# A change to a kernel

A Trainium2 kernel in Tile. Each change is traced through the code before it is run; then its result is given, and at the end why.

## The inputs

From the reference program:

~~~python
D_MODEL = 1024
BATCH = 1
SEQ = 512
DEPTH = 1
N_Q_HEADS = 16
N_KV_HEADS = 2
HEAD_DIM = 64
Q_PER_KV = N_Q_HEADS // N_KV_HEADS
WINDOW = 128
BLOCK = 128
ROPE_THETA = 500000.0
ROPE_DIM = HEAD_DIM // 4
ATTN_W = N_Q_HEADS * HEAD_DIM
KV_W = N_KV_HEADS * HEAD_DIM
CONV_CH = D_MODEL
CONV_WIDTH = 31
D_FF = 2816
PLE_DIM = 256
EPS = 1e-6
NEG_INF = -1e30
SPLIT_SIZES = (ATTN_W, KV_W, KV_W, 2 * CONV_CH, 2 * D_MODEL)
D_IN = sum(SPLIT_SIZES)
CHUNK = 64
MIX_WIDTH = D_MODEL
POOL_WIDTH = MIX_WIDTH // 2
POOL_WINDOWS = (2, 4, 8, 16)
POOL_GROUPS = len(POOL_WINDOWS)
POOL_GROUP_DIM = POOL_WIDTH // POOL_GROUPS
DN_WIDTH = MIX_WIDTH - POOL_WIDTH
DN_HEADS = 4
DN_HEAD_DIM = DN_WIDTH // DN_HEADS
CONV_K = 4
IN_COLS = POOL_WIDTH + 4 * DN_WIDTH + 2 * DN_HEADS
MEM_LEN = 256
XA_HEADS = 4
XA_HEAD_DIM = D_MODEL // XA_HEADS
D_FF_2 = 4 * D_MODEL
_drawn_inputs = setup_inputs
def setup_inputs(seed=0):
    out = dict(first_inputs(seed))
    for name, value in second_inputs(seed + 1).items():
        if name != "x":
            out[name + "_2"] = value
    return out
def setup_inputs(seed=0):
    import zlib
    import numpy as np
    out = dict(_drawn_inputs(seed))
    spreads = {}
    factors = {'q_norm': 8.0,
     'k_norm': 8.0,
     'sinks': 8.0,
     'dw_b': 4.417,
     'conv_ln_g': 2.899,
     'conv_ln_b': 8.0,
     'ffn2_norm': 2.922,
     'ple_gate_norm': 5.893,
     'a_log_2': 3.201,
     'dt_bias_2': 8.0,
     'dn_out_norm_g_2': 4.824,
     'norm_xattn_g_2': 8.0,
     'mem_norm_g_2': 8.0,
     'norm_mlp_g_2': 7.014}
    for name, (base, spread) in spreads.items():
        noise = np.random.default_rng([zlib.crc32(name.encode()), seed]).standard_normal(out[name].shape)
        drawn = base * np.exp(spread * noise) if base else spread * noise
        out[name] = __import__('jax').numpy.asarray(drawn.astype(out[name].dtype))
    for name, factor in factors.items():
        out[name] = (out[name] * factor).astype(out[name].dtype)
    return out
~~~

## The kernel

This version passes the check below. Parts that the changes do not touch are left out, as marked.

~~~python
import math
from contextlib import ExitStack
import numpy as np
import concourse.bass as bass
import concourse.tile as tile
from concourse import mybir
F32 = mybir.dt.float32
F32R = mybir.dt.float32r
AF = mybir.ActivationFunctionType
ALU = mybir.AluOpType
AX = mybir.AxisListType
P = 128
S = 512
D = 1024
ND = D // P
EPS = 1e-6
# ... lines 17 to 21 left out
    ("norm_mix_g_2", 8), ("pool_scale_2", 4), ("conv_w_2", 48), ("a_log_2", 16), ("dt_bias_2", 16),
    ("dn_out_norm_g_2", 1), ("norm_xattn_g_2", 8), ("mem_norm_g_2", 8), ("norm_mlp_g_2", 8),
    ("final_norm_g_2", 8),
]
VOFF, _o = {}, 0
for _n, _c in VEC_COLS:
    VOFF[_n] = _o
    _o += _c
NVEC = _o
CST_COLS = [
    ("ident", 128), ("ones", 128), ("bd64", 128), ("amask", 512), ("ropec", 512), ("ropes", 512),
    ("half", 2), ("triu", 128), ("gt", 128), ("cnt", 64), ("eps", 1),
]
COFF, _o = {}, 0
for _n, _c in CST_COLS:
# ... lines 37 to 42 stand in the diff
MIX_ORDER += [40, 41]
XA_ORDER = [("w_xk_2", m) for m in range(3)]
for _h in range(4):
    for _m in (2 * _h, 2 * _h + 1):
        XA_ORDER.append(("w_xq_2", _m))
        if 3 + _m < 8:
            XA_ORDER.append(("w_xk_2", 3 + _m))
    XA_ORDER += [("w_xv_2", 2 * _h), ("w_xv_2", 2 * _h + 1)]
def unit_plan():
    plan = []
    def add(name, ids, nb=8):
        for i in ids:
            plan.append((name, i, nb))
    def ffn(tag):
# ... lines 57 to 86 left out
class Kern:
    def __init__(self, ctx, tc, a, out, plan):
# ... lines 89 to 91 left out
        self.pc = pool("cst", bufs=1)
        self.pb = pool("big", bufs=1)
        self.pt = pool("tmp", bufs=1)
        self.pw = pool("wts", bufs=1)
        self.dr = pool("dram", bufs=1, space=bass.MemoryType.DRAM)
        self.ps = pool("psum", bufs=1, space=bass.MemoryType.PSUM)
# ... lines 98 to 100 left out
        self.bg = []
    def nm(self, s):
        self.n += 1
        return f"{s}_{self.n}"
    def big(self, s, dt=F32):
        return self.pb.tile([P, 8, S], dt, tag="b16", name=self.nm(s), bufs=5)
    def c5(self, s, bufs=10):
        return self.pm.tile([P, 542], F32, tag="c5", name=self.nm(s), bufs=bufs)
    def t2(self, s, dt=F32, cols=S, tag="t2", bufs=6):
        pool = self.pm if tag == "qs" else self.pt
        return pool.tile([P, cols], dt, tag=tag, name=self.nm(s), bufs=bufs)
    def mm(self):
        return self.ps.tile([P, S], F32, tag="mm", name=self.nm("mm"), bufs=self.MM)
    def pd(self):
        return self.pq.tile([P, S], F32, tag="pd", name=self.nm("pd"), bufs=self.PD)
    def phase(self, name, pd=4):
        ctx, self.PD = ExitStack(), pd
        self.pm = ctx.enter_context(self.tc.tile_pool(name=name, bufs=1))
        self.pq = ctx.enter_context(self.tc.tile_pool(name=name + "_ps", bufs=1, space=bass.MemoryType.PSUM))
        return ctx
    def sm(self):
        return self.ps.tile([P, S], F32, tag="sm", name=self.nm("sm"), bufs=4 - self.MM)
# ... lines 123 to 125 left out
    def ccol(self, name, lo=0, n=None):
        o = COFF[name] + lo
        n = n if n is not None else dict(CST_COLS)[name]
        return self.cst[:, o:o + n]
    AHEAD_DMA, AHEAD_SPLIT, BOOST, MM = 4, 2, 400, 3
    def w_dma(self, i, parts=1):
# ... lines 132 to 134 left out
        st = self.pw.tile([P, nb * P], F32, tag="wst", name=self.nm("wst"), bufs=2)
        self.staged[i] = st
        n = nb * P // parts
        for p in range(parts):
            self.nc.sync.dma_start(st[:, p * n:p * n + n], self.a[name][idx][:, p * n:p * n + n])
    def w_split(self, i, parts=1):
# ... lines 141 to 144 left out
        st = self.staged[i]
        h = self.pw.tile([P, nb * P], F32R, tag="wh", name=self.nm("wh"), bufs=3)
        l = self.pw.tile([P, nb * P], F32R, tag="wl", name=self.nm("wl"), bufs=3)
        self.split_[i] = (h, l)
        n = nb * P // parts
        for p in range(parts):
            c = slice(p * n, p * n + n)
            r = self.nc.scalar.copy(h[:, c], st[:, c])
            self.nc.vector.tensor_tensor(out=l[:, c], in0=st[:, c], in1=h[:, c].bitcast(F32), op=ALU.subtract)
# ... lines 154 to 159 left out
    def w_get(self, name, idx):
# ... lines 161 to 164 left out
        self.staged.pop(i)
        return self.split_.pop(i)
    def tick(self):
        live = []
        for g in self.bg:
            try:
                next(g)
                live.append(g)
            except StopIteration:
                pass
        self.bg = live
    def drain(self):
        while self.bg:
# ... lines 178 to 180 left out
    def mm3(self, ps, h, l, xh, xl, first, last):
        mm = self.nc.tensor.matmul
        self.last_mm = mm(ps, h, xh, start=first, stop=False)
        mm(ps, h, xl, start=False, stop=False)
        mm(ps, l, xh, start=False, stop=last)
    def unit(self, name, idx, xs, evac, N=S, fill=0, mid=None, ps=None):
        self.mark(f"{name}/{idx}")
        wh, wl = self.w_get(name, idx)
        ps = ps or self.mm()
        nb = len(xs)
        for k, (xh, xl) in enumerate(xs):
            sl = slice(k * P, k * P + P)
# ... lines 193 to 197 left out
        with self.tc.high_priority(offset=self.BOOST):
# ... lines 199 to 219 left out
        for wh, wl, ps, evac in begun:
# ... lines 221 to 233 left out
    def split(self, h, l, src, col=None):
        nc = self.nc
        if col is None:
            nc.scalar.copy(h, src)
            nc.vector.tensor_tensor(out=l, in0=src, in1=h.bitcast(F32), op=ALU.subtract)
        else:
            nc.scalar.activation(h, src, AF.Copy, scale=col)
            nc.vector.scalar_tensor_tensor(out=l, in0=src, scalar=col, in1=h.bitcast(F32),
                                           op0=ALU.mult, op1=ALU.subtract)
    def rsqrt(self, ps, n, out, N=S, after=None):
# ... lines 244 to 249 left out
        nc.scalar.activation(r0, lnv, AF.Exp, scale=-0.5)
# ... lines 251 to 253 left out
    def small(self, s, n=16):
        return self.pm.tile([P, n], F32, tag=s, name=self.nm(s))
    def rsqrt_small(self, v, out, tag, after=None):
        nc = self.nc
        n = v.shape[-1]
        lnv, r0 = (self.small(tag + k, n) for k in ("ln", "r0"))
        ln = nc.scalar.activation(lnv[:], v, AF.Ln)
        if after is not None:
            self.preload("natural_log_exp_and_others", after, ln)
        nc.scalar.activation(r0[:], lnv[:], AF.Exp, scale=-0.5)
        nc.vector.tensor_tensor(out=lnv[:], in0=r0[:], in1=r0[:], op=ALU.mult)
        nc.vector.scalar_tensor_tensor(out=lnv[:], in0=v, scalar=-0.5, in1=lnv[:], op0=ALU.mult, op1=ALU.mult)
        nc.vector.scalar_tensor_tensor(out=out, in0=lnv[:], scalar=1.5, in1=r0[:], op0=ALU.add, op1=ALU.mult)
    def preload(self, table, after, before):
        ld = self.nc.scalar.preload_act_table_set(table)
# ... lines 269 to 275 left out
    def feed(self, acc, x, last, N=S):
        nc = self.nc
        if not acc:
            pool = self.pt if acc is self.acc else self.pm
            acc.append(pool.tile([P, S], F32, tag="ss", name=self.nm("ss"))[:, :N])
# ... lines 281 to 283 left out
        self.last_sq = nc.scalar.square(sq, x)
# ... lines 285 to 287 left out
        ps = ps or self.sm()
        self.nc.tensor.matmul(ps[:, :N], self.ccol("ones"), acc[0], start=True, stop=True)
# ... lines 290 to 309 left out
    def lazy_R(self, acc, **k):
        st = []
# ... lines 312 to 316 left out
    def scaled(self, ps, R, tag="t2", bufs=6, N=S):
# ... lines 318 to 342 left out
    def ffn(self, tag, gnext, early=False):
        nc = self.nc
        ctx, held = self.phase(tag + "p"), []
        getR = self.lazy_R(self.acc)
        xs = self.xs()
        for lo, hi in ((0, 8), (8, 16), (16, 22)):
# ... lines 349 to 375 left out
            hs = [(hh[:, k, :], hl[:, k, :]) for k in range(n)]
# ... lines 377 to 393 left out
        ps = self.pd()
# ... lines 395 to 413 left out
    def q_chain(self, c, ps):
        nc = self.nc
        tt = nc.vector.tensor_tensor
# ... lines 417 to 420 left out
        tt(out=rot[:], in0=src[:], in1=self.rcg, op=ALU.mult)
        tt(out=sh[:], in0=sh[:], in1=self.rsg, op=ALU.mult)
        tt(out=rot[:], in0=rot[:], in1=sh[:], op=ALU.add)
        self.split(self.qh[:, c, :], self.ql[:, c, :], rot[:])
        yield
        ps = self.pd()
        sq = self.t2("sq")
        for n in range(4):
            blk = slice(n * P, n * P + P)
            nc.tensor.transpose(ps[:, blk], src[:, blk], self.ccol("ident"))
        self.last_sq = nc.scalar.square(sq[:], ps[:])
# ... lines 432 to 458 left out
        ps = self.pd()
        for b in range(4):
            nc.tensor.transpose(ps[:, b * P:(b + 1) * P], vT[:, b * P:(b + 1) * P], self.ccol("ident"))
# ... lines 462 to 465 left out
    def attn_a(self, grp, b):
# ... lines 467 to 471 left out
        st = self.pm.tile([P, 20], F32, tag="st", name=self.nm("st"), bufs=3)
        mx, nm, sm, es, rc = (st[:, 4 * i:4 * i + 4] for i in range(5))
        for hf in range(2):
            ps = self.pd()
            for par in range(2):
                qs = (slice(None), 2 * grp + hf, slice(b * P, b * P + P))
                kk = (slice(None), g, par, slice(k0, k0 + 256))
                self.mm3(ps[:, par * 256:par * 256 + 256], self.qh[qs], self.ql[qs],
                         self.kph[kk], self.kpl[kk], True, True)
            for par in range(2):
                j = 2 * hf + par
                nc.vector.tensor_tensor_reduce(
                    out=s[:, j, :], in0=ps[:, par * 256:par * 256 + 256], in1=mask, op0=ALU.add, op1=ALU.max,
                    scale=1.0, scalar=-3.0e38, accum_out=mx[:, j:j + 1])
# ... lines 486 to 490 left out
        for j in range(4):
            nc.scalar.activation(s[:, j, :], s[:, j, :], AF.Exp, bias=nm[:, j:j + 1],
                                 scale=qr[:, j:j + 1], accum_out=sm[:, j:j + 1])
# ... lines 494 to 510 left out
                nc.tensor.transpose(ps[:, j * P:j * P + P], s[:, j, kb * P:kb * P + P], self.ccol("ident"))
# ... lines 512 to 517 left out
        ps = self.sm()
# ... lines 519 to 527 left out
    def attention(self):
        steps = [(grp, b) for grp in range(4) for b in range(4)]
        live = []
        while steps or live:
# ... lines 532 to 537 left out
            live = [e for e in live if e[0] < 3]
# ... lines 539 to 584 left out
        ps = self.pd()
        nc.tensor.matmul(ps[:], self.ccol("ones"), self.s1[:], start=True, stop=True)
# ... lines 587 to 598 left out
        for _ in range(self.LN_WAIT):
            yield
        ps = self.pd()
        nc.tensor.matmul(ps[:], self.ccol("ones"), ss[:], start=True, stop=True)
# ... lines 603 to 620 left out
    def mix(self, gnext):
# ... lines 622 to 626 left out
        self.kph = self.pm.tile([P, 2, 2, S], F32R, tag="kph", name="kph")
        self.kpl = self.pm.tile([P, 2, 2, S], F32R, tag="kpl", name="kpl")
        self.vpad = self.pm.tile([P, 4, 2, 2, P], F32, tag="vpad", name="vpad")
        self.negs = self.small("negs")
# ... lines 631 to 633 left out
        run = lambda g: self.bg.append(g)
# ... lines 635 to 641 left out
        for c in range(ND):
            t = self.t2("tcb", tag="qs", bufs=4)
            def ev_cb(ps):
                z = ps if c else self.scaled(ps, getR())
                nc.scalar.activation(t[:], z[:], AF.Tanh, scale=0.5)
# ... lines 647 to 657 left out
        self.q2, self.q_r = self.small("q2", 64), {}
        self.bg.append(self.attention())
        tgd = self.dr.tile([P, 8, S], F32, tag="tgd", name="tgd")
        for i in MIX_ORDER:
            def ev_gb(ps):
                t = self.t2("gb")
                nc.scalar.activation(t[:], ps[:], AF.Tanh, scale=0.5)
# ... lines 665 to 669 left out
        for m in range(ND):
            self.unit("w_in", 26 + m, xn, lambda ps: nc.scalar.activation(a[:, m, :], ps[:], AF.Tanh, scale=0.5),
                      fill=F[3])
            if m == self.LN_AT:
                self.take((1000, 1000), None)
                self.bg.append(self.layer_norm())
# ... lines 676 to 683 left out
        def ev_c(m):
            def ev(ps):
                tg = self.t2("tg", tag="qs", bufs=4)
                nc.sync.dma_start(tg[:], tgd[:, m, :])
                nc.vector.scalar_tensor_tensor(out=tg[:], in0=tg[:], scalar=1.0, in1=ps[:],
                                               op0=ALU.add, op1=ALU.mult)
                nc.vector.tensor_tensor(out=tg[:], in0=tg[:], in1=a[:, m, :], op=ALU.add)
                self.split(mh[:, m, :], ml[:, m, :], tg[:])
# ... lines 692 to 701 left out
    def ple(self, gnext):
        nc = self.nc
        ctx = self.phase("plep")
        pr = self.pm.tile([P, 2, S], F32, tag="pr", name="pr")
        ph = self.pm.tile([P, 2, S], F32R, tag="ph", name="ph")
        pl = self.pm.tile([P, 2, S], F32R, tag="pl", name="pl")
        nc.sync.dma_start(pr[:], self.a["pT"])
        for k in range(2):
            self.split(ph[:, k, :], pl[:, k, :], pr[:, k, :])
        es, acc, getR = [], [], self.lazy_R(self.acc)
        for m in range(ND):
            def ev(ps):
                e = self.c5("e", 8)[:, :S]
                (nc.vector.tensor_copy if m > 4 else nc.scalar.copy)(e, ps[:])
                self.feed(acc, e, m == ND - 1)
                es.append(e)
            self.unit("ple_proj", m, [(ph[:, k, :], pl[:, k, :]) for k in range(2)], ev)
        getE, xs = self.lazy_R(acc, ps=self.pd()), self.xs()
# ... lines 720 to 735 left out
    def bc(self, col, n):
        return col.rearrange("p (a c) -> p a c", c=1).to_broadcast([P, n, P])
    def msk(self, name):
        return self.ccol(name).rearrange("p (a c) -> p a c", a=1).to_broadcast([P, 4, P])
    def dn(self, s):
        return self.pm.tile([P, 4, P], F32, tag=s, name=self.nm(s), bufs=4)
    def gates(self, bar):
        nc = self.nc
        v, tt = nc.vector, nc.vector.tensor_tensor
        yield
        yield
        ps = self.sm()
        for n in range(4):
            nc.tensor.transpose(ps[:, n * P:(n + 1) * P], bar[:, n * P:(n + 1) * P], self.ccol("ident"))
        pv = ps[:].rearrange("p (n c) -> p n c", n=4)
        v4 = lambda t: t[:].rearrange("p (n h) -> p n h", n=4)
        beta, y, w, e, s2, p = (self.small(k) for k in ("beta", "gy", "gw", "ge", "gs2", "gp"))
        v.tensor_scalar(out=v4(beta), in0=pv[:, :, 0:4], scalar1=-1.0, scalar2=80.0, op0=ALU.mult, op1=ALU.min)
        tt(out=v4(y), in0=pv[:, :, 32:36], in1=self.vcol("dt_bias_2", 0, 16).rearrange("p (n h) -> p n h", n=4),
           op=ALU.add)
        v.scalar_tensor_tensor(out=w[:], in0=y[:], scalar=-1.0, in1=y[:], op0=ALU.mult, op1=ALU.max)
        nc.scalar.activation(e[:], w[:], AF.Exp, scale=-1.0)
        nc.scalar.activation(beta[:], beta[:], AF.Exp)
# ... lines 759 to 762 left out
        tt(out=e[:], in0=e[:], in1=w[:], op=ALU.mult)
        tt(out=s2[:], in0=e[:], in1=e[:], op=ALU.mult)
# ... lines 765 to 770 left out
        nc.scalar.activation(e[:], self.vcol("a_log_2", 0, 16), AF.Exp)
        g = self.small("gg")
        v.scalar_tensor_tensor(out=g[:], in0=y[:], scalar=-1.0, in1=e[:], op0=ALU.mult, op1=ALU.mult)
        yield
        yield
        ps = self.sm()
        nc.tensor.matmul(ps[:, 0:16], self.ccol("triu"), g[:], start=True, stop=True)
        nc.tensor.matmul(ps[:, 16:32], self.ccol("gt"), g[:], start=True, stop=True)
        bg, kd = self.small("gbg"), self.small("gkd")
        nc.scalar.activation(bg[:], ps[:, 0:16], AF.Exp)
        nc.scalar.activation(kd[:], ps[:, 16:32], AF.Exp)
        tt(out=bg[:], in0=bg[:], in1=beta[:], op=ALU.mult)
        self.g_beta, self.g_g, self.g_bg, self.g_kd = beta, g, bg, kd
        self.g_last = self.small("glast")
    def conv4(self, raw, ch, out):
        nc = self.nc
        w = lambda j: self.vcol("conv_w_2", ch * 4 + j, 1)
        nc.scalar.activation(out, raw[:, 3:515], AF.Copy, scale=w(3))
# ... lines 789 to 795 stand in the diff
        sq = self.t2("sq")
        for n in range(4):
            blk = slice(n * P, n * P + P)
            nc.tensor.transpose(ps[:, blk], chunk[:, blk], self.ccol("ident"))
        for n in range(4):
# ... lines 801 to 822 stand in the diff
        kT = lambda h: self.kq[:, h, blk]
        qT = lambda h: self.kq[:, 4 + h, blk]
# ... lines 825 to 858 stand in the diff
        for h in range(4):
# ... lines 860 to 913 stand in the diff
                mm(packed(ps[:, h * H:h * H + H], l), A1[:, h, :], halves(U[:, h, :], l, 1), start=True, stop=True)
            if l < 6:
                nc.gpsimd.memset(A1[:], 0.0)
            u_odd = U[:].rearrange("p h (b two w) -> p (h b) two w", two=2, w=1 << l)[:, :, 1, :]
# ... lines 918 to 929 stand in the diff
            mm(ps[:, hs(h)], U[:, h, :], st["u"][:, h, :], start=True, stop=True)
        nc.scalar.copy(st["u"], r3(ps[:]))
        ps = self.pd()
        for h in range(4):
            mm(ps[:, hs(h)], st["w"][:, h, :], U[:, h, :], start=True, stop=True)
        nc.scalar.activation(st["w"], r3(ps[:]), AF.Copy, scale=-1.0)
        yield
        self.ready.add(n)
    def dn_scan(self, sts):
        nc = self.nc
        mm = nc.tensor.matmul
        r3 = lambda t: t.rearrange("p (h c) -> p h c", h=4)
        hs = lambda h: slice(h * P, h * P + P)
        St = self.pm.tile([P, 4, P], F32, tag="St", name="St")
        for n in range(4):
            while n not in self.ready:
                yield
            st = sts[n]
            u, w, at, kd = st["u"], st["w"], st["at"], st["kd"]
            qg = self.kq[:, 4:8, n * P:n * P + P]
            if n:
                ps = self.pd()
                for h in range(4):
                    mm(ps[:, hs(h)], w[:, h, :], St[:, h, :], start=True, stop=True)
                nc.vector.tensor_tensor(out=u, in0=r3(ps[:]), in1=u, op=ALU.add)
                yield
            if n < 3:
                ps = self.pd()
                for h in range(4):
                    mm(ps[:, hs(h)], kd[:, h, :], u[:, h, :], start=True, stop=True)
            po = self.pd()
            for h in range(4):
                if n:
                    mm(po[:, hs(h)], qg[:, h, :], St[:, h, :], start=True, stop=False)
                mm(po[:, hs(h)], at[:, h, :], u[:, h, :], start=n == 0, stop=True)
            if n == 0:
                nc.vector.tensor_copy(St[:], r3(ps[:]))
            elif n < 3:
                for h in range(4):
                    nc.vector.scalar_tensor_tensor(
                        out=St[:, h, :], in0=St[:, h, :], scalar=self.g_last[:, 4 * n + h:4 * n + h + 1],
                        in1=ps[:, hs(h)], op0=ALU.mult, op1=ALU.add)
            self.bg.append(self.dn_out(n, po))
            yield
    def dn_out(self, n, po):
        nc = self.nc
        hs = lambda h: slice(h * P, h * P + P)
        r3 = lambda t: t.rearrange("p (h c) -> p h c", h=4)
        rq = self.r_q[:, 4 * n:4 * n + 4]
        sc = self.pm.tile([P, 12], F32, tag="osc", name=self.nm("osc"), bufs=2)
        ss, v, r = (sc[:, 4 * i:4 * i + 4] for i in range(3))
        sq = self.t2("sq")
        for h in range(4):
            last = nc.scalar.activation(sq[:, hs(h)], po[:, hs(h)], AF.Square, accum_out=ss[:, h:h + 1])
        nc.vector.tensor_tensor(out=v, in0=ss, in1=rq, op=ALU.mult)
        nc.vector.tensor_tensor(out=v, in0=v, in1=rq, op=ALU.mult)
        nc.vector.tensor_scalar(out=v, in0=v, scalar1=1.0 / P, scalar2=EPS, op0=ALU.mult, op1=ALU.add)
        self.rsqrt_small(v, r, "o", last if n == 0 else None)
        nc.vector.tensor_tensor(out=r, in0=r, in1=rq, op=ALU.mult)
        o = self.t2("o")
        nc.vector.tensor_tensor(out=r3(o[:]), in0=r3(po[:]), in1=self.bc(r, 4), op=ALU.mult)
        yield
        yield
        ps = self.pd()
        for h in range(4):
            nc.tensor.transpose(ps[:, hs(h)], o[:, hs(h)], self.ccol("ident"))
        y = self.t2("y")
        blk = slice(n * P, n * P + P)
        nc.vector.tensor_tensor(out=r3(y[:]), in0=r3(ps[:]), in1=self.vz[:, 4:8, blk], op=ALU.mult)
        self.split(self.yd[:, 0:4, blk], self.yd[:, 4:8, blk], r3(y[:]))
    def pool_chunk(self, g, raw):
# ... lines 1001 to 1003 left out
        while sh < w:
# ... lines 1005 to 1009 left out
        t = self.t2("pp")
        ct = self.pm.tile([P, 16], F32, tag="pct", name=self.nm("pct"))
        nc.vector.tensor_tensor(out=ct[:], in0=cur[:, 16:32], in1=self.ccol("cnt", 16 * g, 16), op=ALU.mult)
        nc.vector.scalar_tensor_tensor(out=t[:], in0=cur[:, 16:528], scalar=1.0 / w, in1=raw[:, 16:528],
                                       op0=ALU.mult, op1=ALU.subtract)
        nc.vector.tensor_tensor(out=t[:, :16], in0=ct[:], in1=raw[:, 16:32], op=ALU.subtract)
        yield
        yield
        ps = self.pd()
        nc.tensor.matmul(ps[:], self.wpool[:, g * P:g * P + P], t[:], start=True, stop=True)
        self.split(self.yp[:, g, :], self.yp[:, 4 + g, :], ps[:], self.vcol("pool_scale_2", g))
    def mix2(self, gnext):
        nc = self.nc
        ctx = self.phase("mix2p")
# ... lines 1024 to 1035 stand in the diff
            nc.vector.tensor_tensor(out=t[:, pad:pad + S], in0=ps[:], in1=getR()[:], op=ALU.mult)
            return t
        self.yp = self.big("yp", F32R)
        def ev_u(g):
            return lambda ps: self.bg.append(self.pool_chunk(g, raw(ps, 16)))
        self.group([("w_in_2", 20, lambda ps: self.bg.append(self.gates(self.scaled(ps, getR())))),
                    ("w_in_2", 0, ev_u(0))], xs, 6)
        for g in range(1, 4):
            self.unit("w_in_2", g, xs, ev_u(g))
        for h in range(4):
            def ev_z(ps):
                z = self.vz[:, 4 + h, :]
                nc.vector.tensor_tensor(out=z, in0=ps[:], in1=getR()[:], op=ALU.mult)
                nc.scalar.activation(z, z, AF.Silu)
                nc.vector.tensor_scalar(out=z, in0=z, scalar1=self.vcol("dn_out_norm_g_2"), scalar2=None,
                                        op0=ALU.mult)
# ... lines 1052 to 1066 stand in the diff
                    c = dst[:, off + h, :]
# ... lines 1068 to 1077 stand in the diff
        ys = [(self.yp[:, k, :], self.yp[:, 4 + k, :]) for k in range(4)]
        for m in range(ND):
            while len(self.ready) < 2:
                self.tick()
            self.unit("w_out_20", m, ys, lambda ps: self.resid(m, ps, 1.0, None, False))
        self.drain()
        ys = [(self.yd[:, k, :], self.yd[:, 4 + k, :]) for k in range(4)]
        self.bg.append(self.mem_prep())
        for m in range(ND):
            self.unit("w_out_21", m, ys, lambda ps: self.resid(m, ps, 1.0, gnext, True))
        ctx.close()
    def alive(self, g):
        try:
            next(g)
            return True
        except StopIteration:
            return False
    def xhead(self, h):
        nc = self.nc
        qh, ql = (t[:, 2 * h:2 * h + 2, :] for t in (self.oh, self.ol))
        s = self.pm.tile([P, 4, 256], F32, tag="xs", name=self.nm("xs"), bufs=2)
        for hf in range(2):
            ps = self.pd()
            for i in range(2):
                bl = slice((2 * hf + i) * P, (2 * hf + i) * P + P)
                for d in range(2):
                    kk = 2 * h + d
                    self.mm3(ps[:, i * 256:i * 256 + 256], qh[:, d, bl], ql[:, d, bl],
                             self.xk[:, 0, kk, :], self.xk[:, 1, kk, :], d == 0, d == 1)
            st = self.pm.tile([P, 6], F32, tag="xst", name=self.nm("xst"), bufs=4)
            nm, sm, rc = (st[:, 2 * i:2 * i + 2] for i in range(3))
            p2 = ps[:].rearrange("p (a c) -> p a c", a=2)
            nc.vector.tensor_reduce(nm, p2, axis=AX.X, op=ALU.max, negate=True)
            nc.vector.tensor_scalar(out=nm, in0=nm, scalar1=1.0 / 16, scalar2=None, op0=ALU.mult)
            for i in range(2):
                nc.scalar.activation(s[:, 2 * hf + i, :], p2[:, i, :], AF.Exp, bias=nm[:, i:i + 1],
                                     scale=1.0 / 16, accum_out=sm[:, i:i + 1])
# ... lines 1115 to 1120 left out
        pth = self.pm.tile([P, 2, S], F32R, tag="pth", name=self.nm("pth"), bufs=1)
        ptl = self.pm.tile([P, 2, S], F32R, tag="ptl", name=self.nm("ptl"), bufs=1)
        for mb in range(2):
            ps = self.pd()
            for b in range(4):
                nc.tensor.transpose(ps[:, b * P:b * P + P], s[:, b, mb * P:mb * P + P], self.ccol("ident"))
            self.split(pth[:, mb, :], ptl[:, mb, :], ps[:])
        yield
        for d in range(2):
            ps = self.pd()
            cs = slice((2 * h + d) * P, (2 * h + d) * P + P)
# ... lines 1132 to 1134 left out
            self.split(self.oh[:, 2 * h + d, :], self.ol[:, 2 * h + d, :], ps[:])
    def mem_prep(self):
# ... lines 1137 to 1139 left out
        macc, raw = self.pm.tile([P, M], F32, tag="msum", name="msum"), []
        for i in range(4):
            raw.append(self.c5("memr", 4)[:, :S].rearrange("p (k t) -> p k t", k=2))
            nc.sync.dma_start(raw[i], self.a["memT"][:, 2 * i:2 * i + 2, :])
        for k in range(ND):
            with self.tc.high_priority(offset=self.BOOST):
                src = raw[k // 2][:, k % 2, :]
                sq = self.pm.tile([P, M], F32, tag="msq", name=self.nm("msq"))[:]
# ... lines 1148 to 1150 left out
                self.split(mem[:, 0, k, :], mem[:, 1, k, :], src, self.vcol("mem_norm_g_2", k))
# ... lines 1152 to 1154 left out
        for _ in range(0):
            yield
        self.mem = ops, self.norm_R([macc[:]], N=M, after=self.last_sq)
    last_mm = None
    mem = None
    def xa(self, gnext):
# ... lines 1161 to 1165 left out
        if self.mem is None:
            self.bg.append(self.mem_prep())
            self.drain()
        ms, RM = self.mem
        self.xk = self.pm.tile([P, 2, 8, M], F32R, tag="xk", name="xk")
        self.xv = self.pm.tile([P, 2, 2, D], F32R, tag="xv", name="xv")
        def v_tr(m, t):
            yield
            ps = self.pd()
            for mb in range(2):
                nc.tensor.transpose(ps[:, mb * P:mb * P + P], t[:, mb * P:mb * P + P], self.ccol("ident"))
            self.split(self.xv[:, 0, :, m * P:m * P + P], self.xv[:, 1, :, m * P:m * P + P],
# ... lines 1178 to 1180 left out
        for name, m in XA_ORDER:
            def ev_k(ps):
                t = self.scaled(ps, RM, N=M)
                self.split(self.xk[:, 0, m, :], self.xk[:, 1, m, :], t[:, :M])
            def ev_q(ps):
                t = self.scaled(ps, getR())
                self.split(self.oh[:, m, :], self.ol[:, m, :], t[:])
            def ev_v(ps):
                self.bg.append(v_tr(m, self.scaled(ps, RM, N=M)))
# ... lines 1190 to 1193 left out
            if name == "w_xv_2" and m % 2 == 0:
                self.bg.append(self.xhead(m // 2))
# ... lines 1196 to 1201 left out
    def mlp(self):
# ... lines 1203 to 1205 left out
        for s in range(4):
            hh, hl = self.big("hh", F32R), self.big("hl", F32R)
            for j in range(8):
                def ev(ps):
                    t = self.t2("t")
# ... lines 1211 to 1213 left out
                    self.split(hh[:, j, :], hl[:, j, :], t[:])
                self.unit("w_up_2", 8 * s + j, xs, ev)
            hs = [(hh[:, k, :], hl[:, k, :]) for k in range(8)]
            for m in range(ND - (s == 3)):
                self.unit(f"w_down_2{s}", m, hs, lambda ps: self.resid(m, ps, 1.0, None, s == 3))
                if s == 3:
                    x = self.x[:, m, :]
                    nc.scalar.activation(x, x, AF.Copy, scale=self.vcol("final_norm_g_2", m))
        self.final(hs)
    def final(self, hs):
        nc = self.nc
        self.mark("final/0")
        wh, wl = self.w_get("w_down_23", ND - 1)
        H = S // 2
        half = [slice(0, H), slice(H, S)]
        ps, rs = [self.mm()[:, :H] for _ in half], [self.sm()[:, :H], self.mm()[:, :H]]
        sqs = [self.t2("sq")[:, :H] for _ in half]
        def part(i, ks):
            for k in ks:
                sl = slice(k * P, k * P + P)
                self.mm3(ps[i], wh[:, sl], wl[:, sl], *(t[:, half[i]] for t in hs[k]), k == 0, k == ND - 1)
        def ones(i, src, **k):
            nc.tensor.matmul(rs[i], self.ccol("ones"), src, **k)
        def chunk(i):
            x = self.x[:, ND - 1, half[i]]
            nc.vector.tensor_tensor(out=x, in0=ps[i], in1=x, op=ALU.add)
            self.last_sq = nc.scalar.square(sqs[i], x)
            nc.gpsimd.tensor_scalar(out=x, in0=x, scalar1=self.vcol("final_norm_g_2", ND - 1), scalar2=None,
                                    op0=ALU.mult)
        def norm(i):
            ones(i, sqs[i], start=False, stop=True)
            R = self.t2("R", tag="R", bufs=2)[:, :H]
            self.rsqrt(rs[i], D, R, H, after=None if i else self.last_sq)
# ... lines 1247 to 1253 left out
        chunk(0)
        part(1, range(2))
        for i in range(2):
            ones(i, self.acc[0][:, half[i]], start=True, stop=False)
# ... lines 1258 to 1260 left out
        chunk(1)
# ... lines 1262 to 1286 left out
def tile_w(w, k0=0, k1=None):
    w = w[k0:k1]
    k, m = w.shape
    return np.ascontiguousarray(
        w.reshape(k // P, P, m // P, P).transpose(2, 1, 0, 3).reshape(m // P, P, k))
def cols(v):
    return np.asarray(v).reshape(-1, P).T
def constants():
    c = {}
    f = np.float32
    i = np.arange(P)
    c["ident"] = np.eye(P, dtype=f)
    c["ones"] = np.ones((P, P), f)
    c["bd64"] = (i[:, None] // 64 == i[None] // 64).astype(f)
    qi, kj = i[:, None], np.arange(256)[None]
    m0 = np.where(kj <= qi, 0.0, NEG)
    m1 = np.where((kj > qi) & (kj <= qi + 128), 0.0, NEG)
    c["amask"] = np.concatenate([m0, m1], 1).astype(f)
    inv = np.power(f(500000.0), -np.arange(0, 16, 2, dtype=f) / f(16)).astype(f)
    ang = (np.arange(S, dtype=f)[:, None] * inv[None]).astype(f)
    cos, sin = np.cos(ang).astype(f).T, np.sin(ang).astype(f).T
    rc, rs = np.ones((P, S), f), np.zeros((P, S), f)
    for h in (0, 64):
        rc[h:h + 8], rc[h + 8:h + 16] = cos, cos
        rs[h:h + 8], rs[h + 8:h + 16] = -sin, sin
    c["ropec"], c["ropes"] = rc, rs
    c["half"] = np.stack([i < 64, i >= 64], 1).astype(f)
# ... lines 1314 to 1324 stand in the diff
    c["eps"] = np.full((P, 1), EPS, f)
    return np.ascontiguousarray(np.concatenate([c[n] for n, _ in CST_COLS], 1).astype(f)), lvl
def layout(inp):
    g = {k: np.asarray(v) for k, v in inp.items()}
    a = {}
    a["xT"] = np.ascontiguousarray(g["x"][0].T.reshape(8, P, S).transpose(1, 0, 2))
    a["pT"] = np.ascontiguousarray(g["p"][0, 0].T.reshape(2, P, S).transpose(1, 0, 2))
    a["memT"] = np.ascontiguousarray(g["mem_2"][0].T.reshape(8, P, 256).transpose(1, 0, 2))
    for t in ("ffn1", "ffn2"):
        a[t + "_wgu"] = tile_w(g[t + "_wgu"][0])
        for s, (lo, hi) in enumerate(((0, 8), (8, 16), (16, 22))):
            a[f"{t}_wdown{s}"] = tile_w(g[t + "_wdown"][0], lo * P, hi * P)
    for n in ("w_in", "attn_proj", "conv_proj", "w_out", "ple_proj", "ple_gate_w", "w_xk_2", "w_xv_2",
              "w_xq_2", "w_xo_2", "w_up_2"):
        a[n] = tile_w(g[n][0])
    w = g["w_in_2"][0]
    pad = np.zeros((D, 21 * P), w.dtype)
# ... lines 1342 to 1349 left out
    a["w_pool_2"] = np.ascontiguousarray(g["w_pool_2"][0].transpose(1, 0, 2).reshape(P, 512))
# ... lines 1351 to 1356 left out
    for n in ("q_norm", "k_norm"):
        v[n] = np.concatenate([g[n][0], g[n][0]])[:, None]
    v["q_norm_r"] = v["q_norm"].reshape(2, 64)[:, [*range(8, 16), *range(8), *range(16, 64)]].reshape(P, 1)
    v["sinks"] = np.broadcast_to(g["sinks"][0], (P, 16))
    v["dw_w"] = g["dw_w"][0].reshape(31, 8, P).transpose(2, 1, 0).reshape(P, 248)
    v["conv_w_2"] = g["conv_w_2"][0].reshape(4, 12, P).transpose(2, 1, 0).reshape(P, 48)
    for n in ("a_log_2", "dt_bias_2"):
        v[n] = np.broadcast_to(np.tile(g[n][0], 4), (P, 16))
    a["vec"] = np.ascontiguousarray(np.concatenate([v[n] for n, _ in VEC_COLS], 1))
    a["cst"], a["lvl"] = constants()
    return a
def kernel(**inputs):
    import concourse.bacc as bacc
    from concourse.bass_utils import run_bass_kernel_spmd
# ... lines 1371 to 1378 left out
    got = np.asarray(r.results[0]["out"])
    return np.ascontiguousarray(got.transpose(2, 1, 0).reshape(1, S, D))
~~~

## The check

Each version is built for the chip and then run in the instruction-level simulator with its race detector on. The run must end, and the outputs must be finite and agree with the reference within bounds. A version can fail by a data race, a semaphore race, a deadlock, NaN or inf, wrong values, a read of memory that it has not written, or a refusal by the build. The simulator fills memory that was never written with NaN and refuses most reads of bytes that still belong to an earlier tile. Tile gives a tile its slot at its first write; tiles of one tag take their slots in the order in which the code first writes them, while other ready work may be reordered; a deadlock over slots is found when the kernel is built.

## Change 1, to the kernel above

~~~diff
--- before.py
+++ after.py
@@ -37,6 +37,7 @@
     COFF[_n] = _o
     _o += _c
 NCST = _o
+NLVL = 4 * P + 48
 MIX_ORDER = [0, 1]
 for _c in range(2, 8):
     MIX_ORDER += [32 + _c, _c]
@@ -789,7 +790,7 @@
         for j in range(3):
             nc.vector.scalar_tensor_tensor(out=out, in0=raw[:, j:j + S], scalar=w(j), in1=out,
                                            op0=ALU.mult, op1=ALU.add)
-    def token_squares(self, chunk, j):
+    def token_squares(self, chunk, j, keep=None):
         nc = self.nc
         yield
         ps = self.pd()
@@ -801,22 +802,77 @@
             blk = slice(n * P, n * P + P)
             self.last_sq = nc.scalar.activation(
                 sq[:, blk], ps[:, blk], AF.Square, accum_out=self.qk2[:, j + 4 * n:j + 4 * n + 1])
-    def dn_scales(self):
+        if keep is not None:
+            nc.scalar.copy(keep, ps[:].rearrange("p (n d) -> p n d", n=4))
+    def k_scales(self):
         tt = self.nc.vector.tensor_tensor
-        v, r = (self.pm.tile([P, 32], F32, tag=t, name=t) for t in ("qkv", "qkr"))
-        self.nc.vector.tensor_scalar(out=v[:], in0=self.qk2[:], scalar1=EPS, scalar2=None, op0=ALU.add)
-        self.rsqrt_small(v[:], r[:], "qk", self.last_sq)
-        self.r_k = r[:, 0:16]
-        self.r_q = self.small("rq")
-        self.nc.vector.tensor_scalar(out=self.r_q[:], in0=r[:, 16:32], scalar1=P ** -0.5, scalar2=None,
+        v, self.r_k = self.small("kv"), self.small("rk")
+        self.nc.vector.tensor_scalar(out=v[:], in0=self.qk2[:, 0:16], scalar1=EPS, scalar2=None, op0=ALU.add)
+        self.rsqrt_small(v[:], self.r_k[:], "kk", self.last_sq)
+        self.g_br = self.small("gbr")
+        tt(out=self.g_br[:], in0=self.g_beta[:], in1=self.r_k[:], op=ALU.mult)
+        tt(out=self.g_bg[:], in0=self.g_bg[:], in1=self.r_k[:], op=ALU.mult)
+        tt(out=self.g_kd[:], in0=self.g_kd[:], in1=self.r_k[:], op=ALU.mult)
+    def dq_scales(self):
+        v, self.r_q = self.small("qv2"), self.small("rq")
+        self.nc.vector.tensor_scalar(out=v[:], in0=self.qk2[:, 16:32], scalar1=EPS, scalar2=None, op0=ALU.add)
+        self.rsqrt_small(v[:], self.r_q[:], "qq", self.last_sq)
+        self.nc.vector.tensor_scalar(out=self.r_q[:], in0=self.r_q[:], scalar1=P ** -0.5, scalar2=None,
                                      op0=ALU.mult)
-        self.g_br = self.small("gbr")
-        tt(out=self.g_br[:], in0=self.g_beta[:], in1=self.r_k, op=ALU.mult)
-        tt(out=self.g_bg[:], in0=self.g_bg[:], in1=self.r_k, op=ALU.mult)
-        tt(out=self.g_kd[:], in0=self.g_kd[:], in1=self.r_k, op=ALU.mult)
+    def lcol(self, name, l=0):
+        o, n = {"lvl": (P * (l - 4), P), "bd16": (3 * P, P), "up32": (4 * P, 32), "d16": (4 * P + 32, 16)}[name]
+        return self.lvl[:, o:o + n]
+    def dn_tg(self, n):
+        tg = self.t2("tg")
+        for h in range(4):
+            self.nc.gpsimd.tensor_scalar(out=tg[:, h * P:h * P + P], in0=self.ccol("triu"),
+                                         scalar1=self.g_g[:, 4 * n + h:4 * n + h + 1], scalar2=None, op0=ALU.mult)
+        return tg
+    def dn_blocks(self):
+        nc = self.nc
+        v = nc.vector.tensor_tensor
+        u16 = self.pm.tile([P, 16, 16], F32, tag="u16", name="u16")
+        ex = lambda t: t.rearrange("p (a c) -> p a c", c=1).to_broadcast([P, 16, 16])
+        d16 = self.lcol("d16").rearrange("p (a c) -> p a c", a=1).to_broadcast([P, 16, 16])
+        nc.gpsimd.tensor_copy(u16[:], d16)
+        sel = []
+        for q in range(4):
+            sel.append(self.pm.tile([P, 4, P], F32R, tag="A1", name=self.nm("sel"), bufs=4))
+            nc.gpsimd.tensor_tensor(
+                out=sel[q][:], in0=self.lcol("bd16").rearrange("p (a c) -> p a c", a=1).to_broadcast([P, 4, P]),
+                in1=self.bc(self.lcol("d16")[:, 4 * q:4 * q + 4], 4), op=ALU.mult)
+        while self.fronts < 4:
+            yield
+        g16 = self.pm.tile([P, 16, 16], F32, tag="g16", name="g16")
+        v(out=g16[:], in0=ex(self.g_br[:]), in1=d16, op=ALU.mult)
+        yield
+        ps = self.pd()
+        nc.tensor.matmul(ps[:, :256], self.lcol("bd16"), g16[:].rearrange("p a c -> p (a c)"), start=True, stop=True)
+        v(out=g16[:], in0=ps[:, :256].rearrange("p (a c) -> p a c", c=16), in1=self.ld[:], op=ALU.mult)
+        self.split(self.ldh[:], self.ldl[:], g16[:])
+        yield
+        for js in ((0, 1), (2, 3), (4, 5, 6), (7, 8, 9, 10, 11), (12, 13, 14)):
+            ps, o = self.pd(), 0
+            reps = []
+            for j in js:
+                w = 15 - j
+                r = ps[:, o:o + 16 * w].rearrange("p (a c) -> p a c", c=w)
+                sj = sel[j // 4][:, j % 4, :]
+                nc.tensor.matmul(r, sj, self.ldh[:, :, j + 1:], start=True, stop=False)
+                nc.tensor.matmul(r, sj, self.ldl[:, :, j + 1:], start=False, stop=True)
+                reps.append((j, w, r))
+                o += 16 * w
+            for j, w, r in reps:
+                t = self.pm.tile([P, 16, 15], F32, tag="t16", name=self.nm("t16"))
+                v(out=t[:, :, :w], in0=r, in1=u16[:, :, j:j + 1].to_broadcast([P, 16, w]), op=ALU.mult)
+                v(out=u16[:, :, j + 1:], in0=u16[:, :, j + 1:], in1=t[:, :, :w], op=ALU.add)
+            if js[0] == 4:
+                yield
+        self.u16 = u16
     def dn_chunk(self, n, st):
         nc = self.nc
         tt = nc.vector.tensor_tensor
+        gt_ = nc.gpsimd.tensor_tensor
         mm, tr = nc.tensor.matmul, nc.tensor.transpose
         ones, ident = self.ccol("ones"), self.ccol("ident")
         blk = slice(n * P, n * P + P)
@@ -825,34 +881,46 @@
         r3 = lambda t: t.rearrange("p (h c) -> p h c", h=4)
         hs = lambda h: slice(h * P, h * P + P)
         gcol = slice(4 * n, 4 * n + 4)
-        lvl = lambda l: self.lvl[:, l * P:l * P + P]
+        lvl = lambda l: self.lcol("lvl", l)
         col = lambda t, h: t[:, 4 * n + h:4 * n + h + 1]
         stt = nc.vector.scalar_tensor_tensor
-        tg = self.t2("tg")
-        for h in range(4):
-            nc.gpsimd.tensor_scalar(out=tg[:, hs(h)], in0=self.ccol("triu"),
-                                    scalar1=col(self.g_g, h), scalar2=None, op0=ALU.mult)
+        tg = self.dn_tg(n)
         yield
         ps = self.pd()
         mm(ps[:], self.ccol("gt"), tg[:], start=True, stop=True)
         em = self.t2("em")
         nc.scalar.activation(em[:], ps[:], AF.Exp)
         at = st["at"] = self.dn("at")
-        nc.gpsimd.tensor_tensor(out=at[:], in0=r3(em[:]), in1=self.msk("triu"), op=ALU.mult)
-        ps = self.pd()
-        mm(ps[:], ones, tg[:], start=True, stop=True)
-        eg = self.t2("eg")
-        nc.scalar.activation(eg[:], ps[:], AF.Exp)
-        nc.vector.tensor_copy(self.g_last[:, gcol], r3(eg[:])[:, :, 127])
-        yield
-        lt, U, A1 = (self.dn(k) for k in ("lt", "U", "A1"))
-        T = self.pm.tile([P, 4, P // 2], F32, tag="T", name=self.nm("T"), bufs=4)
+        gt_(out=at[:], in0=r3(em[:]), in1=self.msk("triu"), op=ALU.mult)
+        yield
+        while not self.k_ready:
+            yield
+        lt = self.dn("lt")
         ps = self.pd()
         for h in range(4):
             mm(ps[:, hs(h)], kT(h), kT(h), start=True, stop=True)
         for h in range(4):
             stt(out=lt[:, h, :], in0=ps[:, hs(h)], scalar=col(self.r_k, h), in1=em[:, hs(h)],
                 op0=ALU.mult, op1=ALU.mult)
+        lx = self.pm.tile([P, 4, 32], F32, tag="lx", name=self.nm("lx"))
+        for q in range(4):
+            p = slice(32 * q, 32 * q + 32)
+            gt_(out=lx[p], in0=lt[p, :, p],
+                in1=self.lcol("up32")[p].rearrange("p (a c) -> p a c", a=1).to_broadcast([32, 4, 32]), op=ALU.mult)
+        gt_(out=self.ld[:, gcol, :], in0=lx[:, :, :16], in1=lx[:, :, 16:], op=ALU.add)
+        self.fronts += 1
+        yield
+        while not self.q_ready:
+            yield
+        for _ in range(n // 2):
+            yield
+        tg = self.dn_tg(n)
+        yield
+        ps = self.pd()
+        mm(ps[:], ones, tg[:], start=True, stop=True)
+        eg = self.t2("eg")
+        nc.scalar.activation(eg[:], ps[:], AF.Exp)
+        nc.vector.tensor_copy(self.g_last[:, gcol], r3(eg[:])[:, :, 127])
         ps = self.pd()
         for h in range(4):
             mm(ps[:, hs(h)], kT(h), qT(h), start=True, stop=True)
@@ -860,54 +928,43 @@
             stt(out=at[:, h, :], in0=ps[:, hs(h)], scalar=col(self.r_k, h), in1=at[:, h, :],
                 op0=ALU.mult, op1=ALU.mult)
         qg = self.kq[:, 4:8, blk]
-        tt(out=qg, in0=qg, in1=r3(eg[:]), op=ALU.mult)
-        yield
+        gt_(out=qg, in0=qg, in1=r3(eg[:]), op=ALU.mult)
+        yield
+        while self.u16 is None:
+            yield
+        for _ in range(n - n // 2):
+            yield
         H = P // 2
+        U, A1 = self.dn("U"), self.dn("A1")
+        T = self.pm.tile([P, 4, P // 2], F32, tag="T", name=self.nm("T"), bufs=4)
         def halves(t, l, odd):
             w = 1 << l
             return t.rearrange("p (b two w) -> p b two w", two=2, w=w)[:, :, odd, :]
         def packed(t, l):
             return t.rearrange("p (b w) -> p b w", w=1 << l)
-        def a1_evac(ps, l):
+        def turn(l):
+            ps = self.pd()
+            for h in range(4):
+                tr(ps[:, hs(h)], U[:, h, :], ident)
+            nc.scalar.copy(packed(T[:].rearrange("p h c -> p (h c)"), l), halves(ps[:], l, 0))
+        gt_(out=U[:].rearrange("p h (b r) -> p h b r", r=16),
+            in0=self.u16[:, gcol, :].rearrange("p h (a r) -> p h a r", a=1).to_broadcast([P, 4, 8, 16]),
+            in1=self.lcol("bd16").rearrange("p (a b r) -> p a b r", a=1, r=16).to_broadcast([P, 4, 8, 16]),
+            op=ALU.mult)
+        nc.gpsimd.memset(A1[:], 0.0)
+        st["kd"], st["w"] = self.ktok[:, n], self.kq[:, 0:4, blk]
+        gt_(out=st["w"], in0=st["kd"], in1=self.bc(self.g_bg[:, gcol], 4), op=ALU.mult)
+        yield
+        turn(4)
+        gt_(out=st["kd"], in0=st["kd"], in1=self.bc(self.g_kd[:, gcol], 4), op=ALU.mult)
+        yield
+        for l in range(4, 7):
+            ps = self.pd()
+            for h in range(4):
+                mm(ps[:, h * H:h * H + H], lt[:, h, :], T[:, h, :], start=True, stop=True)
             for h in range(4):
                 stt(out=halves(A1[:, h, :], l, 0), in0=packed(ps[:, h * H:h * H + H], l), scalar=col(self.g_br, h),
                     in1=halves(lvl(l), l, 0), op0=ALU.mult, op1=ALU.mult)
-        ps = self.pd()
-        for h in range(4):
-            tr(ps[:, hs(h)], lt[:, h, :], ident)
-        for h in range(4):
-            stt(out=A1[:, h, :], in0=ps[:, hs(h)], scalar=col(self.g_br, h), in1=lvl(0), op0=ALU.mult, op1=ALU.mult)
-        tt_ = nc.gpsimd.tensor_tensor
-        for h in range(4):
-            tt_(out=packed(T[:, h, :], 1), in0=halves(A1[:, h, :], 1, 0), in1=halves(ident, 1, 0), op=ALU.add)
-        yield
-        ps = self.pd()
-        for h in range(4):
-            tr(ps[:, hs(h)], A1[:, h, :], ident)
-        nc.gpsimd.memset(A1[:], 0.0)
-        tt(out=U[:], in0=r3(ps[:]), in1=self.msk("ident"), op=ALU.add)
-        yield
-        def keys():
-            ps = self.pd()
-            for h in range(4):
-                tr(ps[:, hs(h)], kT(h), ident)
-            st["kd"], st["w"] = self.dn("kd"), self.kq[:, 0:4, blk]
-            for h in range(4):
-                nc.scalar.activation(st["w"][:, h, :], ps[:, hs(h)], AF.Copy, scale=col(self.g_bg, h))
-            for h in range(4):
-                nc.scalar.activation(st["kd"][:, h, :], ps[:, hs(h)], AF.Copy, scale=col(self.g_kd, h))
-        def values():
-            ps = self.pd()
-            for h in range(4):
-                tr(ps[:, hs(h)], self.vz[:, h, blk], ident)
-            st["u"] = self.vz[:, 0:4, blk]
-            for h in range(4):
-                nc.scalar.activation(st["u"][:, h, :], ps[:, hs(h)], AF.Copy, scale=col(self.g_beta, h))
-        for l in range(1, 7):
-            ps = self.pd()
-            for h in range(4):
-                mm(ps[:, h * H:h * H + H], lt[:, h, :], T[:, h, :], start=True, stop=True)
-            a1_evac(ps, l)
             yield
             ps = self.pd()
             for h in range(4):
@@ -918,12 +975,14 @@
             tt(out=u_odd, in0=packed(ps[:, :4 * H], l), in1=u_odd, op=ALU.add)
             yield
             if l < 6:
-                ps = self.pd()
-                for h in range(4):
-                    tr(ps[:, hs(h)], U[:, h, :], ident)
-                nc.scalar.copy(packed(T[:].rearrange("p h c -> p (h c)"), l + 1), halves(ps[:], l + 1, 0))
-                if l in (3, 4):
-                    (keys if l == 3 else values)()
+                turn(l + 1)
+                if l == 4:
+                    ps = self.pd()
+                    for h in range(4):
+                        tr(ps[:, hs(h)], self.vz[:, h, blk], ident)
+                    st["u"] = self.vz[:, 0:4, blk]
+                    for h in range(4):
+                        nc.scalar.activation(st["u"][:, h, :], ps[:, hs(h)], AF.Copy, scale=col(self.g_beta, h))
                 yield
         ps = self.pd()
         for h in range(4):
@@ -1024,12 +1083,16 @@
         self.spill_x()
         getR = self.lazy_R(self.acc)
         xs = self.xs()
-        self.lvl = self.pm.tile([P, 7 * P], F32, tag="lvl", name="lvl")
+        self.lvl = self.pm.tile([P, NLVL], F32, tag="lvl", name="lvl")
         nc.sync.dma_start(self.lvl[:], self.a["lvl"])
         self.wpool = self.t2("wpool", tag="R", bufs=2)
         nc.sync.dma_start(self.wpool[:], self.a["w_pool_2"])
         self.kq, self.vz = self.big("kq"), self.big("vz")
         self.ready = set()
+        self.ktok = self.pm.tile([P, 4, 4, P], F32, tag="ktok", name="ktok")
+        self.ld = self.pm.tile([P, 16, 16], F32, tag="ld", name="ld")
+        self.ldh, self.ldl = (self.pm.tile([P, 16, 16], F32R, tag=t, name=t) for t in ("ldh", "ldl"))
+        self.fronts, self.k_ready, self.q_ready, self.u16 = 0, False, False, None
         def raw(ps, pad):
             t = self.c5("raw", 4)
             nc.gpsimd.memset(t[:, :pad], 0.0)
@@ -1052,15 +1115,14 @@
             self.unit("w_in_2", 16 + h, xs, ev_z)
         self.qk2 = self.small("qk2", 32)
         sts = [{} for _ in range(4)]
-        chunks = [self.dn_chunk(n, sts[n]) for n in range(4)]
-        def staggered():
-            self.dn_scales()
-            live = []
-            while chunks or live:
-                if chunks:
-                    live.append(chunks.pop(0))
-                live = [g for g in live if self.alive(g)]
-                yield
+        def last_squares(c, j, keep):
+            yield from self.token_squares(c, j, keep)
+            if keep is not None:
+                self.k_scales()
+                self.k_ready = True
+            else:
+                self.dq_scales()
+                self.q_ready = True
         for base, ch0, dst, off in ((8, 4, self.kq, 0), (4, 0, self.kq, 4), (12, 8, self.vz, 0)):
             for h in range(4):
                 def ev(ps):
@@ -1068,10 +1130,16 @@
                     self.conv4(raw(ps, 3), ch0 + h, c)
                     nc.scalar.activation(c, c, AF.Silu)
                     if dst is self.kq:
-                        self.bg.append(self.token_squares(c, h + 4 * off))
+                        args = c, h + 4 * off, self.ktok[:, :, h, :] if off == 0 else None
+                        if h < 3:
+                            self.bg.append(self.token_squares(*args))
+                        else:
+                            self.bg.insert(0, last_squares(*args))
                 self.unit("w_in_2", base + h, xs, ev)
-            if off == 4:
-                self.bg.append(staggered())
+                if off == 0 and h in (1, 2):
+                    self.bg += [self.dn_chunk(n, sts[n]) for n in (2 * h - 2, 2 * h - 1)]
+                if off == 0 and h == 3:
+                    self.bg.append(self.dn_blocks())
         self.yd = self.big("yd", F32R)
         self.bg.append(self.dn_scan(sts))
         self.reload_x()
@@ -1314,11 +1382,16 @@
     c["triu"] = (i[:, None] <= i[None]).astype(f)
     c["gt"] = (i[:, None] > i[None]).astype(f)
     lv = []
-    for l in range(7):
+    for l in range(4, 7):
         s = 1 << l
         j, r = i[:, None], i[None]
         lv.append(-((j // (2 * s) == r // (2 * s)) & (r % (2 * s) < s) & (j % (2 * s) >= s)).astype(f))
-    lvl = np.ascontiguousarray(np.concatenate(lv, 1))
+    j, r = i[:, None], i[None]
+    bd16 = (j // 16 == r // 16).astype(f)
+    t = np.arange(32)[None]
+    up32 = -((j % 32 // 16 == t // 16) & (t % 16 > j % 16)).astype(f)
+    d16 = (j % 16 == np.arange(16)[None]).astype(f)
+    lvl = np.ascontiguousarray(np.concatenate(lv + [bd16, up32, d16], 1))
     t = np.arange(16)
     c["cnt"] = np.concatenate(
         [np.broadcast_to((f(1.0) / np.minimum(t + 1, w).astype(f)), (P, 16)) for w in (2, 4, 8, 16)], 1)
~~~

### Trace

1. Hunks in order.
 - `NLVL = 560`: width of the `lvl` tile.
 - `token_squares(keep)`: a Scalar copy of the transposed keys from a `pd` bank to `ktok`.
 - `dn_scales` is split into `k_scales` (qk2 columns 0:16) and `dq_scales` (16:32), with new small tags.
 - `lcol`, `dn_tg`, `dn_blocks`: `sel` in tag "A1", plus `u16`, `g16`, `t16`, `ld`, `ldh`, `ldl`.
 - `dn_chunk`: waits on `k_ready`, `q_ready`, `u16`; `lx`, `fronts`; levels 0 to 3 are replaced by a 16-wide block solve; `kd` moves to `ktok`.
 - `mix2`: new tiles and flags; chunks start after key heads 1 and 2; `last_squares` is inserted at the front of `bg`.
 - `constants`: levels 4 to 6, `bd16`, `up32`, `d16`.

2. Constant layout. Three levels give 384 columns, bd16 128, up32 32, d16 16: 560. `lcol` starts at 0/128/256 for l = 4/5/6, then 384, 512, 544; the last slice ends at 560, equal to `NLVL`. The default l=0 makes the unused "lvl" entry negative, but no call selects it that way. The DRAM declaration of `lvl` is left out.

3. Block solve values. `lx` on partitions 32q..32q+31 takes `lt[p, :, p]`, a 32x32 diagonal square. `up32` keeps the 16-half of the row and columns t%16 > j%16, negated, so adding the halves yields `ld[row, 4n+h, c]`. The matmul by `bd16` of `g_br * d16` gives each row the g_br of column c's token in its block: N[r,c] = -g_br[c]·lt[r,c]. `sel` j has a one where the blocks agree and k%16 = j, so the replica is row j of N. Trip j=0 adds u[:,0]·N[0,c] for c = 1..15; j=7 uses column 7, final after trips 0..6; j=14 updates only column 15. That is U = (I-N)^-1. Keeping high and low F32R parts against an exact 0/1 selector retains precision.

4. PSUM widths. The groups use 16·(15+14)=464, 16·(13+12)=400, 16·(11+10+9)=480, 16·(8+7+6+5+4)=480 and 16·6=96 columns, all within 512. Could a later `start=True` in the same bank spoil an earlier j? The Trainium skill's PSUM page says it clears the written-bits, not the data. Each j issues start and stop back to back before the next j starts, so no open group is hit. Odd widths in F32R moving operands have no rule in the Trainium skill; the question stays unresolved.

5. Operand legality. Each `gt_` operand is SBUF: at, em, lt, lx, ld, U, u16, ktok, kq, eg, g_bg, g_kd and the masks triu, up32 and bd16. PSUM is read only by Vector and Scalar. The expansion into U needs three free dims (4, 8, 16) beside the partitions; the skill describes tensor_tensor with three 3-D patterns and carries partitions separately. The narrow partition slices start at 0/32/64/96, equal for all three operands.

6. Tag "A1". Four `sel` tiles fill its four slots. Could the chunks' A1 tiles wait for ever? `A1` is first written by the memset after `while self.u16 is None` in code order, and every sel matmul precedes `self.u16 = u16`. The sel releases need no A1 tile, so no cycle arises. dtype differs, bytes agree (2048).

7. Tag "t2", six slots. `em` now lives across `while not self.k_ready`. Four chunks hold at most four em. `tg` frees after its matmul, which is issued before its own em is written. While chunks 2 and 3 start, em0, em1, tg2, tg3 and em2 make five; em3 makes six even with no release. The `sq` of the last key head needs one slot with em0, em1, tg2 and tg3 held: it has two. In the second phase four `tg` may wait one yield, but em is dead by then, and `eg` is consumed within its own step. No cycle.

8. Squares. For k, j=h gives columns h+4n; for q, 16+h+4n; all 32 are written. Could `last_squares`, placed first, pass head 2's squares? It yields once first. One tick in the unit between gives head 2 its first step, and the next tick runs head 2's second step while the last head is only yielding. With any tick per unit, qk2's columns 0:16 are complete before `k_scales`. The insert runs in an evacuation, not inside `tick`'s iteration. The first chunk reads `g_g` about nine units after `gates` was queued, which has four yields.

9. In-place writes. `st["w"]` overwrites keys only after kT·kT and kT·qT were traced; Tile orders the reads. `qg` overwrites q after kT·qT and, through `q_ready`, after the squares. `kd` is scaled in `ktok` after `w` was read from it. `ktok[:, n, h, :]` is written for all four heads before `k_ready`.

10. Later levels. `turn(4)` fills T's 256 columns from 16 blocks of 16 even columns of U transposed, the layout the old l=3 tail made. A1 is zeroed before level 4, and again by the retained memset for l<6.

11. Value timing. `st["u"]` transposes `vz[:, h, blk]` at the end of level 4. Could this be traced before the v heads are written? Counting from the last q evacuation for chunk 0: tick 2 q_ready and tg, 3 eg and qg, 4 U, 5 `turn(4)`, 6 A1, 7 U update, 8 the v transpose. Four v units lie between. At one tick a unit the last v head is written around tick 4. At two ticks a unit tick 8 could fall inside the last v unit. Before the change the read came near tick 17. The tick call in `unit` is left out; one-step yields such as the two in `gates` fit one tick per unit. It is the riskiest read.

12. Trace-level waits. `fronts` reaches 4 after `k_ready`; `u16` needs only `fronts`; chunks then need `q_ready` and `u16`. `while len(self.ready) < 2: self.tick()` therefore ends.

13. Space. Growth: ktok 8192, ld/ldh/ldl 3072, u16+g16 2048, t16 960, lx 512, smalls 448; removed: kd 8192, lvl 1344, qk tiles 512. Net +5184 bytes. Visible pools: cst 8992, big 81920, weights 32768, tmp 18432; phase: c5 8704, four dn tags 32768, T 4096, St 2048, lvl 2240, new tiles 14784, smalls and mem_prep about 3650. That is about 210,400, plus the vector columns (some 1.8 KB, partly unprinted), against about 212,992. It is close; the total cannot be completed from printed lines.

14. Weighing. No printed line yields a certain fault. The riskiest new access is the early `vz` read, held safe by the eight-step path against four units. Space near the limit is the second risk, F32R with odd widths third. The forecast is a pass.

Verdict before the run: it passes the check (chance of passing: 72 in 100).

### Result

The version deadlocked.

~~~text
DeadlockException: Deadlock detected!
Tile u16_10779 (needed by I-10780, InstTensorCopy from kernel.py::837) is waiting for a slot of tag 'u16' (without tag= or offset=, a tile's tag is its name) of pool 'mix2p' (bufs=1); all of that tag's slots are held by u16_10118.
Tile sel_1768_10783 (needed by I-10784, InstTensorTensor from kernel.py::841) is waiting for a slot of tag 'A1' of pool 'mix2p' (bufs=4); all of that tag's slots are held by A1_1721_10584, A1_1738_10676, A1_1753_10730, sel_1767_10781.
Tile U_1812_11014 (needed by I-11017, InstTensorTensor from kernel.py::950) is waiting for a slot of tag 'U' of pool 'mix2p' (bufs=4); all of that tag's slots are held by U_1720_10583, U_1737_10675, U_1752_10729, U_1774_10815.
Tile wh_1924_11674 (needed by I-11676, InstTensorCopy from kernel.py::153) is waiting for a slot of tag 'wh' of pool 'wts' (bufs=3); all of that tag's slots are held by wh_1716_10569, wh_1732_10654, wh_1904_11557.
Tile lt_1755_10735 (needed by I-10741, InstTensorScalarPtr from kernel.py::903) is waiting for a slot of tag 'lt' of pool 'mix2p' (bufs=4); all of that tag's slots are held by lt_1625_10074, lt_1628_10090, lt_1646_10167, lt_1649_10183.
Tile wst_1926_11678 (needed by I-11679, InstDMACopy from kernel.py::140) is waiting for a slot of tag 'wst' of pool 'wts' (bufs=2); all of that tag's slots are held by wst_1734_10658, wst_1906_11561.
Tile pd_1785_10863 (needed by I-10864, InstMatmult from kernel.py::850) is waiting for a slot of tag 'pd' of pool 'mix2p_ps' (bufs=4); all of that tag's slots are held by pd_1756_10736, pd_1759_10752, pd_1780_10832, pd_1783_10848.
If the tiles on a line above must be live at the same time, raise bufs= for their tag or give some of them another tag.
  line 1449, in kernel: with tile.TileContext(nc) as tc:
~~~

## Trying a fix

The message shows the setup running twice. The single slot of 'u16' is held by u16_10118 when u16_10779 wants it, and the second sel_1768_10783 wants an "A1" slot beside sel_1767_10781 and the chunks' A1 tiles. `dn_blocks` is queued by `if off == 0 and h == 3`, but two of the three groups have offset 0: (8, 4, self.kq, 0) and (12, 8, self.vz, 0). The value heads therefore queue four more `dn_chunk` and another `dn_blocks`. Hence lt_1755_10735 and U_1812_11014 are fifth tiles for four slots. The first lt, U and A1 tiles wait for later steps traced behind the duplicates. Change 1 wrote both conditions. A repair must queue each generator once; more slots would leave keys and queries scaled twice. The `off == 0` in `args` is guarded by `dst is self.kq`.

~~~diff
--- before.py
+++ after.py
@@ -1137,7 +1137,7 @@
                             self.bg.insert(0, last_squares(*args))
                 self.unit("w_in_2", base + h, xs, ev)
-                if off == 0 and h in (1, 2):
+                if base == 8 and h in (1, 2):
                     self.bg += [self.dn_chunk(n, sts[n]) for n in (2 * h - 2, 2 * h - 1)]
-                if off == 0 and h == 3:
+                if base == 8 and h == 3:
                     self.bg.append(self.dn_blocks())
         self.yd = self.big("yd", F32R)
~~~

`base == 8` names only the key group, so four chunks and one `dn_blocks` run; u16, lt and U then need one, four and four slots. The tile numbers also place chunk 2's U_1752 in the tick of the duplicate's sel_1767, after the last value head, so chunk 0's read of `vz` comes two ticks later and is safe. Left are the space total near its limit, F32R matmuls of odd width and a value fault that the build failure hid. A pass is likely. Chance of passing: 77 in 100.

The patched version was refused by the build.

~~~text
DOES NOT COMPILE: (Matmult: I-10305)Source Kernel "kernel:"File "kernel.py",line 861 [INTERNAL_ERROR] [NCC_IXCG864] ISA check failed
 6# 0x000055858E5A259B in bin/walrus_driver
[cut]
~~~

### A second try, on top of the first

The first fault is gone: no slot deadlock is reported, and a fault that it hid now shows. The refusal, cut at its end, names Matmult I-10305 at line 861. Counting on from line 850, the `bd16` matmul of the first message, line 861 is the `ldh` matmul in `dn_blocks`. Step 4 left its odd widths open. For j = 0 it reads 15 of each 16 columns from column 1, in F32R. "ISA check failed" names no field; odd count or odd start in F32R is the likely one, since the printed F32R matmuls use even starts and widths. The `ldl` matmul has the same form. The repair must free the selection from F32R's form: plain F32 of `g16`, as the `bd16` matmul uses, needs no split and leaves each column where it is.

~~~diff
--- before.py
+++ after.py
@@ -838,5 +838,5 @@
         sel = []
         for q in range(4):
-            sel.append(self.pm.tile([P, 4, P], F32R, tag="A1", name=self.nm("sel"), bufs=4))
+            sel.append(self.pm.tile([P, 4, P], F32, tag="A1", name=self.nm("sel"), bufs=4))
             nc.gpsimd.tensor_tensor(
                 out=sel[q][:], in0=self.lcol("bd16").rearrange("p (a c) -> p a c", a=1).to_broadcast([P, 4, P]),
@@ -850,5 +850,4 @@
         nc.tensor.matmul(ps[:, :256], self.lcol("bd16"), g16[:].rearrange("p a c -> p (a c)"), start=True, stop=True)
         v(out=g16[:], in0=ps[:, :256].rearrange("p (a c) -> p a c", c=16), in1=self.ld[:], op=ALU.mult)
-        self.split(self.ldh[:], self.ldl[:], g16[:])
         yield
         for js in ((0, 1), (2, 3), (4, 5, 6), (7, 8, 9, 10, 11), (12, 13, 14)):
@@ -859,6 +858,5 @@
                 r = ps[:, o:o + 16 * w].rearrange("p (a c) -> p a c", c=w)
                 sj = sel[j // 4][:, j % 4, :]
-                nc.tensor.matmul(r, sj, self.ldh[:, :, j + 1:], start=True, stop=False)
-                nc.tensor.matmul(r, sj, self.ldl[:, :, j + 1:], start=False, stop=True)
+                nc.tensor.matmul(r, sj, g16[:, :, j + 1:], start=True, stop=True)
                 reps.append((j, w, r))
                 o += 16 * w
@@ -1092,5 +1090,4 @@
         self.ktok = self.pm.tile([P, 4, 4, P], F32, tag="ktok", name="ktok")
         self.ld = self.pm.tile([P, 16, 16], F32, tag="ld", name="ld")
-        self.ldh, self.ldl = (self.pm.tile([P, 16, 16], F32R, tag=t, name=t) for t in ("ldh", "ldl"))
         self.fronts, self.k_ready, self.q_ready, self.u16 = 0, False, False, None
         def raw(ps, pad):
~~~

With `sel` and `g16` in F32 no F32R operand is left in `dn_blocks`, and one matmul per j selects the same row of N. `g16` stays unwritten until the last selection, and the widths still fit the bank. Dropping `ldh` and `ldl` frees 2,048 bytes per partition. What remains is that the refusal concerned the three-level pattern itself rather than F32R, or that the run shows a value fault or race that the build hid. A pass is the likelier outcome. Chance of passing: 82 in 100.

The patched version passed the check.

The run confirms both mends for the check; the patched version was not run on a chip. It cures both faults and gives up the F32R hi/lo split of the selection. `g16[:, :, j + 1:]` keeps the pattern and the odd widths in F32, so neither is refused in itself. In F32R the odd start and the odd count were not separated, and the message does not say which `j` I-10305 belongs to. That oddness was the objection stays likely. "The repair must free the selection from F32R's form" is too strong: F32R windows widened to even starts and widths would still fit 512 columns in every group.

## Why change 1 failed

Generators queued under a loop condition are queued once for each row that meets it, as the printed tuple decides. Before the change `if off == 4:` matched the q row alone and queued one `staggered()`, so four chunks were the total.

The second point comes from the build: it refused the F32R selection matmul, whose `j = 0` trip reads an odd start and an odd count of columns in each run of 16, and accepted the same windows in F32. The older F32R matmuls printed here read even, contiguous runs, and the removed levels 0 to 3 used F32.

On a chip. The build stops while the instructions are being ordered, so no program exists and nothing reaches a chip.

The trace in hindsight. Step 1 wrote "chunks start after key heads 1 and 2" and no later step ran the `base, ch0, dst, off` loop through its third row.

Step 6 counted one set of `sel` and four `A1`, and step 7 four chunks. With the true counts of eight chunks and two `dn_blocks`, step 6's "no cycle" fails, and step 7's count is false, though the message lists no wait on `t2`. Step 12's conclusion holds: the message is raised at `with tile.TileContext(nc) as tc:`, where the traced instructions are ordered, so the Python loop over `self.ready` had ended. Step 9 also assumed one set: a second `dn_chunk` over the same `blk` reads keys after `st["w"]` has overwritten them. Step 14's "No printed line yields a certain fault" is false, since the condition and the tuple are both printed.

Step 4 rightly named the odd F32R widths and left them open, and step 14 ranked them third; the build then refused the F32R matmul that has them. The early `vz` read of step 11, ranked first, stands in the patched version, which passed. Step 13's space worry stopped no run, though the patched version needs 2,048 bytes per partition less.

To carry over. When a change hangs one-time work on a loop condition, evaluate it for every row of the printed loop tuple, and count how many generators get queued against each tag's `bufs`. Treat an F32R operand with an odd start, an odd width or interrupted runs as a risk of its own when no passing line has one.
